# A change to a kernel

A Trainium2 kernel in raw Bass. Each change is traced through the code before it is run; then its result is given, and at the end why.

## The inputs

From the reference program:

~~~python
D_MODEL = 1024
BATCH = 1
SEQ = 1024
DEPTH = 1
CHUNK = 64
RET_HEADS = 8
RET_DQK = 64
RET_DV = 128
SB_HEADS = 8
SB_DH = 64
SB_BLOCK = 128
D_FF = 4 * D_MODEL
ROPE_BASE = 10000.0
EPS = 1e-6
RET_QK = RET_HEADS * RET_DQK
RET_V = RET_HEADS * RET_DV
SB_W = SB_HEADS * SB_DH
IN_SPLITS = (RET_QK, RET_QK, RET_V, RET_V, SB_W, SB_W, SB_W, D_MODEL, D_MODEL)
D_IN = 2 * RET_QK + 2 * RET_V + 3 * SB_W + 2 * D_MODEL
kernel_name = "hybrid_retention_stickbreaking_block"
_drawn_inputs = setup_inputs
def setup_inputs(seed: int = 0) -> dict:
    key = jax.random.key(seed)
    ks = jax.random.split(key, 18)
    nrm = jax.random.normal
    f32 = jnp.float32
    x = nrm(ks[0], (BATCH, SEQ, D_MODEL), f32)
    c = nrm(ks[1], (BATCH, D_MODEL), f32)
    offset = jax.random.randint(ks[2], (BATCH, 1), 0, 256, dtype=jnp.int32) * CHUNK
    positions = (offset + jnp.arange(SEQ, dtype=jnp.int32)[None, :]).astype(jnp.int32)
    ada_w = nrm(ks[3], (DEPTH, D_MODEL, 6 * D_MODEL), f32) * D_MODEL ** -0.5
    ada_b = 0.01 * nrm(ks[4], (DEPTH, 6 * D_MODEL), f32)
    pre_mix_g = 1.0 + 0.02 * nrm(ks[5], (DEPTH, D_MODEL), f32)
    post_mix_g = 1.0 + 0.02 * nrm(ks[6], (DEPTH, D_MODEL), f32)
    pre_ffn_g = 1.0 + 0.02 * nrm(ks[7], (DEPTH, D_MODEL), f32)
    post_ffn_g = 1.0 + 0.02 * nrm(ks[8], (DEPTH, D_MODEL), f32)
    w_in = nrm(ks[9], (DEPTH, D_MODEL, D_IN), f32) * D_MODEL ** -0.5
    ret_gn_g = 1.0 + 0.02 * nrm(ks[10], (DEPTH, RET_V), f32)
    w_ret_branch = nrm(ks[11], (DEPTH, RET_V, D_MODEL), f32) * RET_V ** -0.5
    w_sb_branch = nrm(ks[12], (DEPTH, SB_W, D_MODEL), f32) * SB_W ** -0.5
    w_out = nrm(ks[13], (DEPTH, D_MODEL, D_MODEL), f32) * D_MODEL ** -0.5
    w_ff1 = nrm(ks[14], (DEPTH, D_MODEL, D_FF), f32) * D_MODEL ** -0.5
    w_ff2 = nrm(ks[15], (DEPTH, D_FF, D_MODEL), f32) * D_FF ** -0.5
    return {"x": x, "c": c, "positions": positions, "ada_w": ada_w, "ada_b": ada_b,
            "pre_mix_g": pre_mix_g, "post_mix_g": post_mix_g, "pre_ffn_g": pre_ffn_g,
            "post_ffn_g": post_ffn_g, "w_in": w_in, "ret_gn_g": ret_gn_g,
            "w_ret_branch": w_ret_branch, "w_sb_branch": w_sb_branch, "w_out": w_out,
            "w_ff1": w_ff1, "w_ff2": w_ff2}
def setup_inputs(seed=0):
    import zlib
    import numpy as np
    out = dict(_drawn_inputs(seed))
    spreads = {}
    factors = {'ada_b': 3.199,
     'pre_mix_g': 3.441,
     'post_mix_g': 4.805,
     'pre_ffn_g': 53.121,
     'post_ffn_g': 81.11,
     'ret_gn_g': 60.729}
    for name, (base, spread) in spreads.items():
        noise = np.random.default_rng([zlib.crc32(name.encode()), seed]).standard_normal(out[name].shape)
        drawn = base * np.exp(spread * noise) if base else spread * noise
        out[name] = __import__('jax').numpy.asarray(drawn.astype(out[name].dtype))
    for name, factor in factors.items():
        out[name] = (out[name] * factor).astype(out[name].dtype)
    return out
~~~

## The kernel

This version passes the check below. Parts that the changes do not touch are left out, as marked.

~~~python
import math
from contextlib import ExitStack
import numpy as np
import concourse.bass as bass
from concourse import mybir
P = 128
D = 1024
S = 1024
T = S // P
KC = D // P
HALF = 512
CHUNK = 64
# ... lines 13 to 24 left out
FF_UNITS, FF_PRODS, FF_EVS = 11, 7, 32
# ... lines 26 to 39 left out
EA_GATE = EA_STICK + 16 * STICK_G
EA_RET = EA_GATE + 8 * GATE_G
EA_MERGE = EA_RET + 8 * RET_G
EA_OUT = EA_MERGE + 4 * MERGE_G
EA_FF = EA_OUT + OUT_TILES * OUT_G
EV_GATE = 0
EV_RET = EV_GATE + 8 * GATE_G
# ... lines 47 to 124 left out
def build_block(nc, x, wstream, ada, ada_rows, smalls, pos, ident, maskd, dprime, adab, postg, out, m1_dram, mods, x2_dram, ops):
# ... lines 126 to 129 left out
    with ctx:
# ... lines 131 to 236 left out
        ps = ctx.enter_context(nc.psum_tensor("ps", [P, 8, HALF], f32))
# ... lines 238 to 261 left out
        w_split, stick_whi, out_whi = sem("w_split"), sem("stick_whi"), sem("out_whi")
        gemm_done = sem("gemm_done")
        ev_act, ev_dve = sem("ev_act"), sem("ev_dve")
# ... lines 265 to 278 left out
        state_done, o_done, o_copied = sem("state_done"), sem("o_done"), sem("o_copied")
# ... lines 280 to 296 left out
        def _(sp):
# ... lines 298 to 316 left out
            def piece_in(n):
                for h in range(2):
                    load(wstream[2 * n + h, :, :], h, (w_split, 4 * n + 2 * h - 2))
# ... lines 320 to 338 left out
            with sp.Fori(PC_GATE + 7, PC_FF) as n:
                for slot in range(2):
                    load(wstream[ds(2 * n + slot, 1), :, :].rearrange("a p n -> (a p) n"), slot,
                         (w_split, 4 * n + 2 * slot - 2))
# ... lines 343 to 347 left out
            for c in range(2):
                load(unit(0, c), c, (w_split, 4 * PC_FF - 2 + 2 * c))
# ... lines 350 to 422 left out
        def _(pool):
            def piece(n, use, slot, free):
                if free is not None:
                    pool.wait_ge(gemm_done, free)
                for h in range(2):
                    part = slice(h * RAW, (h + 1) * RAW)
                    pool.wait_ge(raw_full[h], 16 * use)
                    nc.gpsimd.tensor_tensor(w_hi[:, slot, part], raw[:, h, :], zero[:, 0:1].broadcast_to([P, RAW]), ALU.add).then_inc(w_split, 1)
                    pool.wait_ge(w_split, 4 * n + 2 * h + 1)
                    nc.gpsimd.tensor_tensor(w_lo[:, slot, part], raw[:, h, :], w_hi[:, slot, part].bitcast(f32),
                                            ALU.subtract).then_inc(w_split, 1)
            nc.gpsimd.memset(zero[:, :], 0.0).then_inc(zero_set, 1)
            pool.wait_ge(zero_set, 1)
            for n in range(PC_GATE + 2):
                for h in range(2):
# ... lines 438 to 441 left out
                    nc.gpsimd.tensor_tensor(w_lo[:, n % 2, part], raw[:, h, :], w_hi[:, n % 2, part].bitcast(f32),
                                            ALU.subtract).then_inc(w_split, 2)
# ... lines 444 to 455 left out
            for j in range(5, OUT_G):
                for h in range(2):
                    part = slice(h * RAW, (h + 1) * RAW)
                    pool.wait_ge(out_whi, 2 * (j - 5) + h + 1)
                    nc.gpsimd.tensor_tensor(w_lo[:, j % 2, part], raw[:, h, :], w_hi[:, j % 2, part].bitcast(f32),
                                            ALU.subtract).then_inc(w_split, 2)
# ... lines 462 to 583 left out
        def _(pe):
# ... lines 585 to 593 left out
            def piece_T(n, slot, xh, xl, free, bank=lambda j: pg[:, j % 4, :], chunks=KC, cols=256, order=TT, after=None):
                pe.wait_ge(w_split, 4 * n + 4)
# ... lines 596 to 604 left out
            def piece_N(n, slot, xh, xl, free, chunks=KC, cols=256, after=None, tiles=range(T), bank=lambda t: pg[:, t % 4, 0:256], ready=None):
                pe.wait_ge(w_split, 4 * n + 4)
# ... lines 607 to 690 left out
            def times_v(U):
# ... lines 692 to 696 left out
                if sub == 0 and k in FIRST_UNIT:
                    pe.wait_ge(ev_act, EA_STICK + TILE_AT["v", g, i] + 1)
# ... lines 699 to 708 left out
            def stick_tile(n, k0=0, k1=KC):
# ... lines 710 to 712 left out
                if k0 == 0:
                    pe.wait_ge(w_split, 4 * piece + 4)
                    if n >= 4:
                        pe.wait_ge(*((ev_act, EA_STICK + n - 1) if STICK_TILE[n - 2][0] in "va" else (qk_low, LOW_AFTER[n - 1])))
# ... lines 717 to 726 left out
            def gate_tile(j):
                m, th = TT[j]
                pe.wait_ge(w_split, 4 * (PC_GATE + 1) + 4)
                if j < 3:
                    pe.wait_ge(sg_done, 4 * ALL_UNITS - 4 + 2 * j)
                else:
                    pe.wait_ge(ev_act, EA_GATE + 3)
                tile(pg[:, j, :], lambda k: tuple(w[:, 1, k * 256 + m * P:k * 256 + (m + 1) * P] for w in (w_hi, w_lo)),
                     lambda k: tuple(a[:, k, th * HALF:(th + 1) * HALF] for a in (a_hi, a_lo)), KC)
            for k in range(KC):
                pe.wait_ge(n1_split, 2 * (k + 1))
                stick_tile(0, k, k + 1)
                stick_tile(1, k, k + 1)
                if k < 2:
                    x_transposed(6 + k)
            for u in CHUNKS_AFTER[1]:
                x_transposed(u)
            for U in range(ALL_UNITS + 2):
                if U == 2:
                    pe.wait_ge(n1_split, 32)
                if U >= 2:
                    weights_transposed(U - 2)
                if U < ALL_UNITS:
                    scores(U)
                for n, k0, k1 in STICK_BESIDE.get(U, ()):
                    stick_tile(n, k0, k1)
                    for u in CHUNKS_AFTER.get(n, ()):
                        x_transposed(u)
                if U >= ALL_UNITS:
                    gate_tile(U - ALL_UNITS)
                if U >= 2:
                    times_v(U - 2)
            def ada_row(v):
                pe.wait_ge(ada_acc, 8 * v + 8)
                if v == 3:
                    pe.wait_ge(ada_ev, 2 + 2 * v)
                for hv in range(2):
                    last = nc.tensor.matmul(ada_bank(v, hv), ones[:, 0:1], acc[:, v, hv, :], start=True, stop=True)
                last.then_inc(ada_mm, 1)
            for g in range(GATE_G):
                ea, ev = EA_GATE + 8 * g, EV_GATE + 8 * g
                n = PC_GATE + 3 * g
                if g:
                    piece_T(n, g % 2, a_hi, a_lo, lambda j: (ev_dve, ev - 3 + j))
                    ada_row(1)
                    piece_T(n + 1, 1 - g % 2, a_hi, a_lo, lambda j: (ev_act, ea + j + 1))
                    ada_row(2)
                else:
                    gate_tile(2)
                    gate_tile(3)
                    pe.wait_ge(sbt_split, 8)
                piece_T(n + 2, g % 2, sbt_hi, sbt_lo, lambda j: (ev_act, ea + j + 5) if j < 4 else (ev_dve, ev + j - 3),
                        chunks=4, cols=HALF, order=tuple((m, th) for m in range(4) for th in range(2)))
                ada_row(3 * g)
            def ret_group(g, sub, it):
                ea, ev = EA_RET + 8 * g, EV_RET + 12 * g
                n = PC_RET + 3 * g
                def qk_transposed(i):
                    pe.wait_ge(rot_done, 8 * g + i + 1)
                    if i >= 2:
                        pe.wait_ge(qkT_ready, 8 * g + i - 1)
                    for m in range(2):
                        last = nc.tensor.transpose(px[:, i % 2, m * P:(m + 1) * P], qk[:, i, m * P:(m + 1) * P], id_f[:, :])
                    last.then_inc(qk_tr, 1)
                def before(t):
                    if g and t < 3:
                        for u in ((0, 1), (2,), (3,))[t]:
                            r_transposed(g - 1, u)
                piece_N(n, sub, a_hi, a_lo, lambda t: None if t < 2 else (ev_dve, ev - 5 + t) if t < 6 else (ev_dve, ev + t - 5),
                        after=before, bank=qk_bank)
                piece_N(n + 1, 1 - sub, a_hi, a_lo,
                        lambda t: (ev_dve, ev + 3 + t) if t < 4 else (ev_act, ea + t - 3), after=qk_transposed)
                def scores(i):
                    pe.wait_ge(qkT_ready, 8 * g + (8 if i == 0 else i + 1))
                    for h in range(2):
                        last = nc.tensor.matmul(s_banks[:, h, :], qkT[64 * h:64 * h + 64, i, P:2 * P],
                                                qkT[64 * h:64 * h + 64, i, 0:P], start=True, stop=True)
                    last.then_inc(s_done, 1)
                def g_steps(lo, hi):
                    for step in range(lo, hi):
                        (m, th), k = TT[step // KC], step % KC
                        out_ = pg[:, step // KC, :]
                        (wh, wl), (xh, xl) = ((a[:, sub, k * 256 + m * P:k * 256 + (m + 1) * P] for a in (w_hi, w_lo)),
                                              (a[:, k, th * HALF:(th + 1) * HALF] for a in (a_hi, a_lo)))
                        nc.tensor.matmul(out_, wh, xh, start=(k == 0), stop=False)
                        nc.tensor.matmul(out_, wh, xl, start=False, stop=False)
# ... lines 813 to 820 stand in the diff
                        pe.wait_ge(kdec_done, 8 * g + i + 1)
# ... lines 822 to 828 stand in the diff
                        pe.wait_ge(state_done, 7 * g + i)
                    for h in range(2):
                        e = slice(h * RET_DV, (h + 1) * RET_DV)
                        last = nc.tensor.matmul(o_banks[:, h, :], st_sb[:, i % 2, h, :], vr[:, i, e], start=True, stop=(i == 0))
                    if i:
                        for h in range(2):
                            e = slice(h * RET_DV, (h + 1) * RET_DV)
                            last = nc.tensor.matmul(o_banks[:, h, :], qkT[64 * h:64 * h + 64, i, 0:P],
                                                    state[64 * h:64 * h + 64, (i - 1) % 2, e], start=False, stop=True)
# ... lines 838 to 846 stand in the diff
                if u >= 2:
                    pe.wait_ge(r_gated, 4 * g + u - 1)
                for q in range(4):
                    last = nc.tensor.transpose(px[:, u % 2, q * P:(q + 1) * P],
                                               qk[:, 4 * th + q, h * P:(h + 1) * P], id_f[:, :])
                last.then_inc(r_tr, 1)
            for g in range(RET_G):
                ret_group(g, g % 2, g // 2)
            def last_r(j):
                for u in ((0, 1), (2,), (3,), ())[j]:
                    r_transposed(RET_G - 1, u)
            piece_T(PC_MERGE, 0, a_hi, a_lo, lambda j: None if j < 2 else (ev_dve, EV_MERGE - 5 + j), bank=gate_bank, after=last_r)
            pe.wait_ge(r_lo_done, 4 * RET_G)
            piece_T(PC_MERGE + 1, 1, r_hi, r_lo, lambda j: None if j < 2 else (ev_dve, EV_MERGE - 3 + j), bank=branch_bank)
            with pe.Fori(1, MERGE_G) as g:
                piece_T(PC_MERGE + 2 * g, 0, a_hi, a_lo, lambda j: (ev_act, EA_MERGE + 4 * g - 3 + j), bank=gate_bank)
                piece_T(PC_MERGE + 2 * g + 1, 1, r_hi, r_lo, lambda j: (ev_dve, EV_MERGE + 4 * g - 3 + j), bank=branch_bank)
            def h2_transposed(u):
                th, c = divmod(u, KC)
                pe.wait_ge(n2_x, 4 * (th + 1))
                if u >= 4:
                    pe.wait_ge(n2_split, 2 * (u - 3))
                for q in range(4):
                    src = xb[:, q, c * P:(c + 1) * P] if th else x_lo[:, 2 * q + c // 4, (c % 4) * P:(c % 4 + 1) * P]
                    last = nc.tensor.transpose(px[:, u % 4, q * P:(q + 1) * P], src, id_f[:, :])
                last.then_inc(n2_tr, 1)
            for p in range(OUT_G):
                if p == 4:
                    pe.wait_ge(mix_lo, 10)
                def after(t):
                    idx = 4 * p + t % 4 - 24
                    if 0 <= idx < 4:
                        h2_transposed(2 * idx)
                        h2_transposed(2 * idx + 1)
                piece_N(PC_OUT + p, p % 2, a_hi, a_lo,
                        lambda t: (ev_act, EA_OUT + 4 * p + t % 4 - 3) if p else (ev_act, EA_MERGE + 4 * MERGE_G - 1 + t) if t < 2
                        else (ev_dve, EV_MERGE + 4 * MERGE_G - 3 + t),
                        after=after, tiles=range(4 * (p // 4), 4 * (p // 4) + 4),
                        ready=(lambda k: (mix_lo, k + 1)) if p == 0 else None)
            def weight_half(slot, c):
                return tuple(w[:, slot, c * HALF:(c + 1) * HALF] for w in (w_hi4, w_lo4))
            def hidden_half(slot, c, t):
                return tuple(f[:, slot, c, t * P:(t + 1) * P] for f in (f_hi, f_lo))
            def ff_hidden(g, order):
                for j, (c, th) in enumerate(order):
                    pe.wait_ge(ff_wlo, FF_UNITS * g + c + 1)
                    if j >= 4 or isinstance(g, int) and g == 0:
                        pe.wait_ge(ev_act, EA_FF + 8 * g + j - 3)
                    else:
                        pe.wait_ge(ff_ev, FF_EVS * g - FF_EVS + E_P3 + j + 1)
                    tile(pg[:, j % 4, :],
                         lambda k: tuple(w[:, c, k * P:(k + 1) * P] for w in (w_hi4, w_lo4)),
                         lambda k: tuple(r_[:, k, th * HALF:(th + 1) * HALF] for r_ in (r_hi, r_lo)), KC,
                         ready=(lambda k: (n2_split, 4 * j + 2 * k + 2)) if isinstance(g, int) and g == 0 and j % 4 == 0 else None)
                    if isinstance(g, int) and g == 0 and j in (2, 3):
                        for u in range(4 * j, 4 * j + 4):
                            h2_transposed(u)
            def passes_t(bank, hidden, weight, start, stop, skip):
                (fh, fl), (wh, wl) = hidden, weight
                nc.tensor.matmul(bank, fh, wh, start=start, stop=False, skip_group_check=skip)
                nc.tensor.matmul(bank, fh, wl, start=False, stop=False, skip_group_check=skip)
                return nc.tensor.matmul(bank, fl, wh, start=False, stop=stop, skip_group_check=skip)
            def product(g, i, banks, start, free, unit, slot):
                pe.wait_ge(ff_wlo, unit + i + 1)
                pe.wait_ge(ff_lo, FF_PRODS * g + i + 1)
                for t in range(4):
                    if free(t) is not None:
                        pe.wait_ge(*free(t))
                    for c in range(2):
                        last = passes_t(banks[:, t, :], hidden_half(P_FSLOT[i], c, t), weight_half(slot[i], c),
                                        start and c == 0, c == 1, not start)
                    last.then_inc(gemm_done, 1)
            def second_products(g, unit, slot, free_px, free_pg):
                ev = FF_EVS * g
                product(g, P1, px, True, free_px, unit, slot)
                product(g, P4, pg, True, free_pg, unit, slot)
                product(g, P6, px, False, lambda t: (ff_ev, ev + E_P1 + t + 1), unit, slot)
                product(g, P5, pg, True, lambda t: (ff_ev, ev + E_P4 + t + 1), unit, slot)
                product(g, P7, px, False, lambda t: (ff_ev, ev + E_P6 + t + 1), unit, slot)
                product(g, P3, pg, False, lambda t: (ff_ev, ev + E_P5 + t + 1), unit, slot)
                product(g, P2, px, True, lambda t: (ff_ev, ev + E_P7 + 2 * t + 2), unit, slot)
            def ff_group(g):
                ea, ev = EA_FF + 8 * g, FF_EVS * g
                ff_hidden(g, H_ORDER if g else H_TOKENS)
                second_products(g, FF_UNITS * g + 4, P_WSLOT, lambda t: (ff_ev, ev - FF_EVS + E_P2 + t + 1) if g else None,
                                lambda t: (ev_act, ea + 4 + t + 1))
# ... lines 933 to 996 left out
        def _(act):
# ... lines 998 to 1037 left out
            def high(n):
# ... lines 1039 to 1041 left out
                if kind == "v":
                    nc.scalar.activation(vs[:, at, tok, :, :].rearrange("p a d -> p (a d)"), bank[:, 0:256], ACT.Copy).then_inc(ev_act, 1)
                elif kind == "a":
                    m, th = TT[tok]
                    nc.scalar.activation(m1s[:, m, th * HALF:(th + 1) * HALF], bank, ACT.Sigmoid).then_inc(ev_act, 1)
                else:
                    nc.scalar.activation(qk_hi[at % 2][:, "qk".index(kind), tok * HALF:(tok + 1) * HALF], bank, ACT.Copy,
                                         scale=SB_DH ** -0.5 if kind == "q" else 1.0).then_inc(ev_act, 1)
# ... lines 1050 to 1090 left out
            for g in range(GATE_G):
                for j in range(8):
# ... lines 1093 to 1096 left out
                    nc.scalar.activation(m1s[:, 4 * g + 2 * (j // 4) + m, th * HALF:(th + 1) * HALF],
                                         pg[:, j % 4, :], ACT.Sigmoid).then_inc(ev_act, 1)
# ... lines 1099 to 1107 left out
            def ret_group(g, sub):
                act.dma_start(dp[:, sub, :, :], dprime[ds(g, 1), :, :, :].rearrange("a p h n -> (a p) h n")).then_inc(dp_in[sub], 16)
                tl = TL_RET + RET_TILES * g
                for i in range(T):
                    act.wait_ge(gemm_done, tl + 8 + i + 1)
                    nc.scalar.activation(vr[:, i, :], pg[:, i % 4, 0:256], ACT.Copy).then_inc(ev_act, 1)
# ... lines 1114 to 1136 left out
            with act.Fori(0, MERGE_G) as g:
                for j in range(4):
                    act.wait_ge(gemm_done, TL_MERGE + MERGE_TILES * g + j + 1)
                    act.wait_ge(gl_mm, 4 * g + j + 1)
                    nc.scalar.activation(gate[:, j % 2, :], gate_bank(j), ACT.Sigmoid).then_inc(ev_act, 1)
# ... lines 1142 to 1156 left out
            def square_y(t):
                act.wait_ge(ev_act, EA_OUT + (16 if t < 4 else 29 + t - 4))
# ... lines 1159 to 1177 left out
            for e in range(OUT_TILES * OUT_G):
# ... lines 1179 to 1183 left out
                nc.scalar.activation(y[:, 4 * (e // 16) + q, p * 256:(p + 1) * 256], pg[:, e % 4, 0:256], ACT.Copy).then_inc(ev_act, 1)
# ... lines 1185 to 1218 left out
            def hidden(g, order, j):
# ... lines 1220 to 1222 left out
                nc.scalar.activation(part, pg[:, j % 4, :], ACT.Relu).then_inc(ev_act, 1)
                act.wait_ge(ev_act, EA_FF + 8 * g + j + 1)
# ... lines 1225 to 1396 left out
        def _(dve):
# ... lines 1398 to 1463 left out
            def low(n):
                kind, at, tok = STICK_TILE[n]
                m, cols = "qk".index(kind), slice(tok * HALF, (tok + 1) * HALF)
                dve.wait_ge(ev_act, EA_STICK + n + 1)
# ... lines 1468 to 1521 left out
            for g in range(GATE_G):
                for m in range(12, 28) if g else range(4):
                    ada_step(m)
                for j in range(8):
# ... lines 1526 to 1528 left out
                    dve.wait_ge(ev_act, EA_GATE + 8 * g + 8)
# ... lines 1530 to 1632 left out
            def merge(g, after=None):
                for j in range(4):
# ... lines 1635 to 1638 left out
                    dve.wait_ge(ev_act, EA_MERGE + 4 * g + j + 1)
# ... lines 1640 to 1916 left out
    ps = []
# ... lines 1918 to 1990 left out
~~~

## The check

Each version is built for the chip and then run in the instruction-level simulator with its race detector on. The run must end, and the outputs must be finite and agree with the reference within bounds. A version can fail by a data race, a semaphore race, a deadlock, NaN or inf, wrong values, a read of memory that it has not written, or a refusal by the build. The simulator fills memory that was never written with NaN and refuses most reads of bytes that still belong to an earlier tile.

## Change 1, to the kernel above

~~~diff
--- before.py
+++ after.py
@@ -813,8 +813,10 @@
                         last = nc.tensor.matmul(out_, wl, xh, start=False, stop=(k == KC - 1))
                         if k == KC - 1:
                             last.then_inc(gemm_done, 1)
+                pe.wait_ge(ev_act, ea + 5)
+                pe.wait_ge(w_split, 4 * (n + 2) + 4)
+                g_steps(0, 2)
                 pe.wait_ge(ev_act, ea + 8)
-                pe.wait_ge(w_split, 4 * (n + 2) + 4)
                 scores(0)
                 for i in range(T):
                     if i < T - 1:
@@ -822,7 +824,7 @@
                         if i:
                             pe.wait_ge(state_done, 7 * g + i)
                         nc.tensor.matmul(kv_bank, qk[:, i, P:2 * P], vr[:, i, :], start=True, stop=True).then_inc(kv_done, 1)
-                    g_steps(3 * i, 3 * i + 1)
+                    g_steps(3 * i + 2, 3 * i + 3)
                     pe.wait_ge(st_ready, 8 * g + i + 1)
                     if i:
                         pe.wait_ge(o_copied, 8 * g + i)
@@ -838,9 +840,9 @@
                     last.then_inc(o_done, 1)
                     if i < T - 1:
                         scores(i + 1)
-                    g_steps(3 * i + 1, 3 * i + 3)
+                    g_steps(3 * i + 3, 3 * i + 5)
                 pe.wait_ge(o_copied, 8 * g + 8)
-                g_steps(3 * T, 4 * KC)
+                g_steps(3 * T + 2, 4 * KC)
             def r_transposed(g, u):
                 th, h = divmod(u, 2)
                 pe.wait_ge(rnorm_done, 16 * g + 8 * (th + 1))
~~~

### Trace

1. Hunk by hunk.
- Hunk 1: before the chunk loop, adds a wait `ev_act, ea + 5`, moves the `w_split` wait above `ea + 8`, and adds `g_steps(0, 2)` (bank `pg[:, 0, :]`, weight slot `sub`).
- Hunk 2: `g_steps(3 * i, 3 * i + 1)` becomes `g_steps(3 * i + 2, 3 * i + 3)`.
- Hunk 3: `g_steps(3 * i + 1, 3 * i + 3)` becomes `(3 * i + 3, 3 * i + 5)`; the tail starts at `3 * T + 2`.

2. Coverage. The prefix does steps 0, 1. Trip i=0 does 2, then 3, 4. Trip i=1 does 5, then 6, 7. Trip i=4 does 14, then 15, 16. Trip i=7 does 23, then 24, 25. The tail does 26 to 31. All 32 steps occur once, in order; `start` falls at k=0 and `stop` at k=7 of each bank.

3. Is bank 0 free at the prefix? `piece_N(n + 1, ...)` writes `pg[:, t % 4, 0:256]`, so bank 0 holds tiles 0 and 4. ACT evicts with `nc.scalar.activation(vr[:, i, :], pg[:, i % 4, 0:256], ...).then_inc(ev_act, 1)`. `ea` grows by 8 per group, matching the eight copies. The fifth copy, i=4, brings `ev_act` to `ea + 5`; it is the last ACT read of bank 0. TensorE issued tile 4 earlier, and the Trainium skill's PSUM page says matmul writes land in issue order. ACT may still be reading banks 1 to 3, which that page permits beside a write to bank 0. The two steps therefore have a free bank.

4. Are the prefix operands ready? Steps 0, 1 read `w_hi[:, sub, ...]` and `w_lo`, and `w_split` at `4 * (n + 2) + 4` is waited on just before them. `a_hi` and `a_lo` were already read by pieces n and n+1. Could the moved wait hang? Only `ea + 8` was passed between its old and new places, and that is a wait, not work. PE has issued every matmul of pieces n and n+1 by then, so nothing that can release slot `sub` or the vr copies is postponed. It closes.

5. `scores(0)` and the first kv matmul still sit behind `ea + 8`, so the complete `vr` and bank 3's last vr tile keep their cover.

6. Completion counts. Only k=7 steps increment `gemm_done`: 7, 15, 23, 31. Step 7 moves from trip 2 to trip 1, step 15 from the first part of trip 5 to the last part of trip 4, and step 23 from the end of trip 7 to its first part. Step 31 stays after `o_copied, 8 * g + 8`. Each comes no later than before and in the same order, with PE the issuer, so a consumer waiting by count cannot starve or match another tile.

7. Bank 3 is the serious place. Formerly the loop ended at step 23, bank 2, and bank 3 began only after `o_copied, 8 * g + 8`. Now steps 24, 25 write `pg[:, 3, :]` at trip 7 before that wait. Does `kv_bank` or `o_banks` share it? The definitions are left out, so the waits must be used.

8. Suppose `kv_bank` is in bank 3. The last kv matmul is at i=6. At i=7, before the output matmuls, `pe.wait_ge(state_done, 7 * g + i)` requires 7g+7, the seventh state update. The same semaphore already guards overwriting `kv_bank` on each earlier trip, so its increment covers the kv read. Trip 7's first part does only step 23, in bank 2; step 24 comes after that wait. Trip 6 reaches only 20, 21, 22, still bank 2. No kv data is lost.

9. Suppose instead `o_banks` covers bank 3: step 24 would hit output 7. The printed frees point elsewhere. In `piece_N(n, ...)` tiles 2 to 5 wait `ev - 3` to `ev`, the four g evictions, hence pg 0 to 3. Tiles 0, 1 have `None` free, so their banks must be released by the previous group's final `o_copied`, while tiles 6, 7 follow evictions of tiles 0, 1. Transposes occupy `px[:, 0:2]`, and `scores(0)` waits on all eight `qkT_ready`. That places outputs in px 2, 3 and scores in px 0, 1, leaving pg 3 for kv. The tail wait stays in place for the next group.

10. Start flags: step 24's `start` clears bank 3 bits only, after kv was consumed; the prefix clears bank 0 after vr tile 4. The open g groups are in banks separate from the score, output and kv groups, so no partial sum is cut.

11. Forecast: a pass. The riskiest access is step 24 into bank 3 ahead of the final `o_copied`; `state_done` at 7g+7 closes it for kv, and the inferred px placement closes it for outputs.

Verdict before the run: it passes the check (chance of passing: 88 in 100).

### Result

The version failed with a data race.

~~~text
PsumBankConflict: PSUM bank conflict (core 0): Activation READ(ps) and the earlier PE WRITE(ps) both use PSUM bank 3, partitions 0-31, and nothing orders them: the earlier instruction is PE instruction #3238 and engine Activation is only synchronized with PE instructions through #3237.
Prior Instruction I-4704 :  PE Matmult out=[dt.float32@ps_set+1536:[[4096, 128], [1, 512]]] in=[dt.float32r@a_hi_set+512:[[8192, 128], [1, 512]], dt.float32r@w_hi_set+128:[[4096, 128], [1, 128]]] start_tensor_calc=True stop_tensor_calc=False tile_size=(128, 128) tile_position=(0, 0) 
Current Instruction I-10645 : ACT Activation wait:S[o_done]>=R[Activation_tmp_10626] out=[dt.float32@qk_set+1792:[[2048, 128], [1, 256]]] in=[dt.float32@ps_set+1536:[[4096, 128], [512, 2], [1, 128]], 0, 1, 0] func=ActivationFunctionType.Copy  update:S[o_copied]++1
~~~

## Trying a fix

The reader is the Activation copy that waits on `o_done` and increments `o_copied`. Its input starts at ps+1536 and takes two runs 512 floats apart, so `o_banks` covers banks 3 and 4. The writer, PE #3238, opens `pg[:, 3, :]`: offsets +512 in `a_hi` and +128 in `w_hi` are th=1, m=1, k=0, hence step 24. Hunk 3's `g_steps(3 * i + 3, 3 * i + 5)` reaches steps 24 and 25 at i=7, after the output matmuls but before `o_copied, 8 * g + 8`. Activation is ordered only through #3237. Step 9 of the trace inferred the wrong placement. Both steps must follow that final wait. Capping the last trip at `3 * T` and starting the tail there does so; an earlier wait would also hold, but would stall the loop.

~~~diff
--- before.py
+++ after.py
@@ -841,7 +841,7 @@
                     if i < T - 1:
                         scores(i + 1)
-                    g_steps(3 * i + 3, 3 * i + 5)
+                    g_steps(3 * i + 3, min(3 * i + 5, 3 * T))
                 pe.wait_ge(o_copied, 8 * g + 8)
-                g_steps(3 * T + 2, 4 * KC)
+                g_steps(3 * T, 4 * KC)
             def r_transposed(g, u):
                 th, h = divmod(u, 2)
~~~

Trip 7 now issues only step 23, in bank 2; its second range is empty. Steps 24 to 31 follow `o_copied, 8 * g + 8`, as before the change, so bank 3 is released. All 32 steps still occur once, with four `gemm_done` increments. The early steps 0 and 1 keep their bank 0 and weight waits. The remaining risk is a left-out consumer that relied on the later completion of tiles 0 to 2, or a fault in later groups; both look small. Chance of passing: 90 in 100.

The patched version passed the check.

The pass confirms that nothing but steps 24 and 25 ahead of the final `o_copied` wait failed the check; the patched version was not run on a chip. The patch cures the fault and keeps the early steps 0 and 1. It gives up issuing 24 and 25 beside output 7's copy. "would stall the loop" is false of one place: directly before trip 7's last `g_steps`, the wait would delay only steps that need it.

## Why change 1 failed

The rule is the one on the Trainium skill's PSUM page: two engines in one bank and quadrant at once raise an error and spoil reads. The race detector therefore asks for an order between them. Before the change, the loop stopped at step 23, the last step of bank 2, and `pe.wait_ge(o_copied, 8 * g + 8)` stood directly before step 24. A chip would be exposed too (not run): step 24 also overwrites the columns being copied.

The trace in hindsight. Step 7 had found the right place: "Now steps 24, 25 write `pg[:, 3, :]` at trip 7 before that wait." Step 9 then asked whether `o_banks` covers bank 3 and dismissed it with "That places outputs in px 2, 3". It assumed a bank layout from the free waits of `piece_N(n, ...)`, although that call uses `bank=qk_bank`, and a `None` there does not show which bank the outputs hold. Its "leaving pg 3 for kv" falls too, since the message shows bank 3 holding the outputs.

The diff's own context spoke against it. The kernel before the change puts `pe.wait_ge(o_copied, 8 * g + 8)` exactly between step 23 and step 3 * T = 24 = 3 * KC, where bank 3 begins. Step 9 explained that wait away: it "stays in place for the next group".

Step 10's statement that the g groups lie in banks separate from the output falls with it, as does step 11's claim that the placement closes the risk. Steps 2, 6 and 8 recount correctly.

To carry over. When TensorE writes move across a wait on another engine's PSUM access, find the first write that enters a new bank, and treat the wait that stood directly before it as that bank's release unless printed lines show otherwise.
